# A change to a kernel

A Trainium2 kernel in raw Bass. Each change is traced through the code before it is run; then its result is given, and at the end why.

## The inputs

From the reference program:

~~~python
D_MODEL = 1024
BATCH = 1
SEQ = 512
DEPTH = 2
DEC_BATCH = 8
DEC_SEQ = 16
PAST_LEN = 256
CHUNK = 64
CONV_W = 4
EPS = 1e-6
SSD_HEADS = 16
SSD_HEAD_DIM = 64
SSD_INNER = SSD_HEADS * SSD_HEAD_DIM
SSD_GROUPS = 2
SSD_STATE = 64
SSD_CONV_DIM = SSD_INNER + 2 * SSD_GROUPS * SSD_STATE
LRU_WIDTH = 1024
LRU_BLOCKS = 16
LRU_BLOCK_DIM = LRU_WIDTH // LRU_BLOCKS
LRU_C = 8.0
PEER_HEADS = 8
PEER_KEYS = 128
PEER_EXPERTS = PEER_KEYS * PEER_KEYS
PEER_KEY_DIM = 256
PEER_TOPK = 16
PEER_BLOCK = 128
Z_END = SSD_INNER
XBC_END = Z_END + SSD_CONV_DIM
DT_END = XBC_END + SSD_HEADS
LX_END = DT_END + LRU_WIDTH
LY_END = LX_END + LRU_WIDTH
GS_END = LY_END + D_MODEL
IN_COLS = GS_END + D_MODEL
kernel_name = 'hybrid_ssd_rglru_peer_stream_step'
~~~

The reference program's inputs, by name, type and shape:

~~~text
x_prompt: float32 [1, 512, 1024]
x_sample: float32 [8, 16, 1024]
c_prompt: float32 [1, 1024]
c_sample: float32 [8, 1024]
state_ssd: float32 [2, 8, 16, 64, 64]
state_ssd_conv: float32 [2, 8, 3, 1280]
state_lru: float32 [2, 8, 1024]
state_lru_conv: float32 [2, 8, 3, 1024]
ln1_w: float32 [2, 1024]
ln2_w: float32 [2, 1024]
w_mod: float32 [2, 1024, 6144]
b_mod: float32 [2, 6144]
w_in: float32 [2, 1024, 6416]
ssd_conv_w: float32 [2, 4, 1280]
ssd_conv_b: float32 [2, 1280]
ssd_dt_bias: float32 [2, 16]
ssd_a_log: float32 [2, 16]
ssd_d: float32 [2, 16]
ssd_norm_w: float32 [2, 1024]
lru_conv_w: float32 [2, 4, 1024]
lru_conv_b: float32 [2, 1024]
lru_wa: float32 [2, 16, 64, 64]
lru_ba: float32 [2, 1024]
lru_wx: float32 [2, 16, 64, 64]
lru_bx: float32 [2, 1024]
lru_lambda: float32 [2, 1024]
w_br_ssd: float32 [2, 1024, 1024]
w_br_lru: float32 [2, 1024, 1024]
w_out: float32 [2, 1024, 1024]
peer_wq: float32 [2, 1024, 2048]
peer_k1: float32 [2, 128, 128]
peer_k2: float32 [2, 128, 128]
peer_u: float32 [2, 16384, 1024]
peer_v: float32 [2, 16384, 1024]
final_norm_w: float32 [1024]
~~~

## The kernel

This version passes the check below. Parts that the changes do not touch are left out, as marked.

~~~python
import concourse.bass as bass
from concourse import mybir
from contextlib import ExitStack
F32 = mybir.dt.float32
U32 = mybir.dt.uint32
ALU = mybir.AluOpType
ACT = mybir.ActivationFunctionType
AX = mybir.AxisListType
DEPTH, D, P = 2, 1024, 128
KT = D // P
H = P // 2
SEQ, STREAMS, SLEN = 512, 8, 16
TT = SEQ + STREAMS * SLEN
NT = TT // P
HEADS, HD, NS = 16, 64, 64
CONVC = D + 4 * NS
W = 4
HIST = W - 1
EPS = 1e-6
PH, KEYS, TOPK = 8, 128, 16
PICKS = PH * TOPK
BLOCK = 32
BLOCKS = P // BLOCK
UNITS = PICKS
PAIRS = UNITS // 2
QUADS = UNITS // BLOCKS
Z0, X0, DT0, LX0, LY0, GS0, GL0 = 0, D, D + CONVC, D + CONVC + HEADS, 2 * D + CONVC + HEADS, 3 * D + CONVC + HEADS, \
    4 * D + CONVC + HEADS
NEG = -3.0e38
RING = 8
SLOTS = 4
TILES_E = DEPTH * NT
FIRST, COUNT = (0, 3), (3, 2)
T0 = (0, 3 * P)
NG = (3 * P, 2 * P)
PN = (3 * P, P)
REGIONS = 2 * DEPTH
CUT = (2, 2)
def out_first(r):
    return CUT[r // 2] if r % 2 else 0
def out_count(r):
    return NT - CUT[r // 2] if r % 2 else CUT[r // 2]
TILE0 = [NT * (r // 2) + out_first(r) for r in range(REGIONS)]
ROW = 3 * P
X_AT, L_AT, S_AT = 0, 10 * ROW + 2 * P, 18 * ROW + 4 * P
TZ, TX, TLX, TLY, TGS, TGL, TBS, TBL, TOUT, TWQ, TILES = 0, 8, 18, 26, 34, 42, 50, 58, 66, 74, 90
NW, BA, BX, SCB, SCW, HALVED = 0, 8, 16, 24, 34, 74
# ... lines 48 to 51 left out
def bases(g):
    b = {"N1": 0, "X": 12}
    b["S"] = b["X"] + 13
    b["Z"] = b["S"] + (19 if g == 0 else 15)
    b["LX"] = b["Z"] + 8
    b["LRU"] = b["LX"] + 9
    b["M"] = b["LRU"] + 8
    b["OUT"] = b["M"] + 33
    b["Q"] = b["OUT"] + 18
    b["END"] = b["Q"] + 22
    b["N2"], b["QE"] = b["OUT"] + 9, b["Q"] + 18
    return b
BASE = [bases(r % 2) for r in range(REGIONS)]
LENGTH = [BASE[r]["END"] for r in range(REGIONS)]
FINAL = 8
EARLY = 2
def norm_of(n):
    return n + (n >= 2 * EARLY)
def part(n, early):
    if n == 2 * EARLY:
        return (n, 0, 2 * P) if early else (n + 1, 2 * P, 3 * P)
    return norm_of(n), 0, P * out_count(n // 2) if n % 2 else NG[n // 2 % 2]
MOD_AT = {**{c: c for c in range(4)}, **{BASE[0]["X"] + c: 4 + c for c in range(8)}, **{BASE[0]["Z"] + c: 12 + c for c in range(12)}}
SHARE = {"N1": 4, "X": 14, "S": 11, "Z": 18, "LX": 17, "LRU": 24, "M": 17, "OUT": 18, "N2": 3, "Q": 24, "QE": 6}
def share(r, i):
    if r >= REGIONS:
        return 1
    if r == EARLY and i < BASE[r]["X"]:
        return 2
    name = max((BASE[r][name], name) for name in SHARE if BASE[r][name] <= i)[1]
    tiles = out_count(r) if i >= BASE[r]["M"] else COUNT[r % 2]
    return SHARE[name] * (0.75 if tiles == 2 and name not in ("S", "N1", "N2") else 1)
TAKE_OUT, TURN_OUT, ADD = (2, 3), (3, 5), (4, 6)
TURN_H, COPY_H = ((5, 6), (8, 11)), ((6, 7), (9, 12))
def around(s, p):
    if s == TILES_E:
        return BLOCKS * s - 1, None, p
    e, block, quad, place = segment(s, 2 * p)
    i = 2 * p // length(s)
    past = BLOCKS * s + block - 1 if i > BLOCKS * (passes(s) - 1) or s and i == 0 else None
    after = (s, (block + 1) % BLOCKS) if i + 1 < BLOCKS * passes(s) else (s + 1, 0) if s + 1 < TILES_E else None
    return past, after, place // 2
def plan():
# ... lines 95 to 103 left out
    def window(pairs, steps, at, till):
        total, past, n = sum(share(*s) for s in steps), 0, 0
        for q, pair in enumerate(pairs):
            first = n
            while n < len(steps) and (q + 1 >= till or (past + share(*steps[n]) / 2) * (till - at) <= total * (q + 1 - at)):
                past += share(*steps[n])
                n += 1
            out.append((pair, steps[first:n]))
        assert n == len(steps)
    def pairs_of(*tiles):
        return [(s, p) for s in tiles for p in range(PAIRS)]
    def steps_of(r):
        return [(r, i) for i in range(LENGTH[r])]
    half = [BASE[r]["Q"] + 14 for r in range(REGIONS)]
    first = fresh + pairs_of(1)
    window(first[:-2], steps_of(1)[:half[1]], 0, len(first) - 2)
    window(first[-2:] + pairs_of(2)[:12], steps_of(1)[half[1]:], 0, 12)
    window(pairs_of(2)[12:50], [], 0, 1)
    window(pairs_of(2)[50:], [(EARLY, i - BASE[EARLY]["X"]) for i in range(BASE[EARLY]["X"])], 1, 13)
    window(pairs_of(3, 4)[:124], steps_of(2)[:half[2]], 9, 124)
    window(pairs_of(3, 4)[124:] + pairs_of(5)[:12], steps_of(2)[half[2]:], 0, 14)
    last = TILE0[3]
    free = pairs_of(*range(5, last))[12:]
    window(free[:-2], steps_of(3)[:half[3]], 0, len(free) - 2)
    window(free[-2:] + pairs_of(last)[:12], steps_of(3)[half[3]:], 0, 12)
    window(pairs_of(*range(last, 9))[12:16 + PAIRS * (8 - last)], [], 0, 1)
    window(pairs_of(8)[16:], [(REGIONS + t, i) for t in range(3) for i in range(FINAL)], 0, 44)
# ... lines 131 to 133 left out
    for i in range(FINAL):
        out.append((None, [(REGIONS + 4, i)]))
    return out
PLAN = plan()
def weight_positions():
    pos, n = {}, 0
    for r in range(REGIONS):
        for name, count in (("X", 10), ("Z", 8), ("LX", 8), ("LRU", 16), ("M", 32), ("OUT", 8), ("Q", 16)):
            pos[r, name] = n
            n += count
    return pos
POS = weight_positions()
LOADS = 98
def loads_in(r, i):
    return sum(each for name, count, each in (("X", 10, 1), ("Z", 8, 1), ("LX", 8, 1), ("LRU", 8, 2), ("M", 32, 1), ("OUT", 8, 1), ("Q", 16, 1))
               if 0 <= i - BASE[r][name] < count)
PER = {"zeroed": 2, "sampled": 2, "modset": 3, "zscaled": 8, "xfill": 18, "conved": 18, "tapped": 18, "kept": 18, "xth": 10, "silued": 10, "acb": 2, "ea": 2, "seg": 4, "e": 4, "w": 2, "y": 2, "ys": 2,
# ... lines 151 to 157 left out
       "tail_t": 7, "tail_c": 7,
       "q_taken": 16, "qturn": 1, "scores": 8, "p0": 1, "q_ex_in": 4, "q_ex_out": 4,
       "mod_main": 1, "mod_row": 1, "mod_sum": 1, "mod_add": 1}
CONSTS = 14
WRITTEN = DEPTH * 192
def same_group(s):
    return s % NT not in (CUT[s // NT] - 1, NT - 1)
def within(s):
    return sum(1 for u in range(s + 1) if same_group(u))
def choice_at(t):
    return PAIRS * (t - 1) + {1: 30, 3: 14, 4: -20, 6: 30, 8: 16, 9: 16}.get(t, 8)
def choice(s, p):
    for t in (s + 1, s + 2):
        if t < TILES_E and same_group(t - 1) and 0 <= PAIRS * s + p - choice_at(t) <= 28:
            return t, PAIRS * s + p - choice_at(t)
    return None, None
def passes(s):
    return 2 if s in TILE0 else 1
def length(s):
    return QUADS // passes(s)
def segment(s, u):
    i, place = divmod(u, length(s))
    h, block = divmod(i, BLOCKS)
    return BLOCKS * sum(passes(t) for t in range(s)) + i, block, h * length(s) + place, place
def spreads(s):
    return BLOCKS * BLOCKS * sum(passes(t) for t in range(s + 1))
def state_loads(l, i):
    return sum(1 for u in range(DEPTH) for v in range(16) if (u, v) <= (l, i) and v % 5 == i % 5)
def state_stores(l, j):
    return sum(1 for u in range(DEPTH) for v in range(8) if (u, v) <= (l, j) and (8 + v) % 5 == (8 + j) % 5)
def chosen(r):
    return PH * sum(out_count(u) for u in range(r))
def build(nc, a):
    ctx = ExitStack()
    with ctx:
        def sb(name, shape, dt=F32):
            return ctx.enter_context(nc.sbuf_tensor(name, shape, dt))
        def sem(name):
            return ctx.enter_context(nc.semaphore(name))
        gathered = [sem(f"gathered_{n}") for n in range(RING)]
        wready = [sem(f"weight_ready_{s}") for s in range(SLOTS)]
        mod_in = [sem(f"mod_in_{s}") for s in range(4)]
        state_in = [sem(f"state_in_{s}") for s in range(5)]
        state_out = [sem(f"state_out_{s}") for s in range(5)]
        written = sem("written")
        tails_out = sem("tails_out")
        loaded = {n: sem("loaded_" + n) for n in ("x", "vec", "c", "keys", "hist", "wdt")}
        consts = sem("consts")
        U = {n: sem("setup_" + n) for n in ("c", "exp", "ax", "vectors")}
        projected = sem("projected")
        S = {n: sem(n) for n in PER}
        E = {n: sem("peer_" + n) for n in ("ready", "spread", "dots", "gelu", "wgt", "diag", "used", "osb", "h_turned", "h_rows",
                                           "o_turned", "o_read", "exp_in", "exp_out")}
        F = {n: sem("final_" + n) for n in ("sq", "sum", "mean", "root", "y", "turned", "copied")}
        stepped = sem("dve_step")
        def at(name, n, i=0):
            return n * PER[name] + i + 1
        xT = sb("xT", [P, KT, TT])
        hT = sb("hT", [P, KT, TT])
        ring = sb("ring", [P, RING, 2 * D])
        wslot = sb("wslot", [P, SLOTS, D])
        hrow = sb("hrow", [P, 2, D])
        osb = sb("osb", [P, 2, 2 * P])
        blend8 = sb("blend8", [P, KT, BLOCK])
        diag = sb("diag", [P, RING, BLOCK])
        hid, gel, wgt = (sb(n, [P, 2 * RING]) for n in ("hid", "gel", "wgt"))
        picked = sb("picked", [P, 2, BLOCKS, 2, QUADS])
        units = sb("units", [P, 2, BLOCKS, 2, QUADS])
        best = sb("best", [P, 3, PH, 4 * TOPK])
        best0 = sb("best0", [P, 4 * TOPK])
        both = sb("both", [P, 2, TOPK * TOPK])
        cand, ccut = both[:, 0:1, :], both[:, 1:2, :]
        cut = ccut.rearrange("p o (s k) -> p (o s) k", s=2)
        sums = sb("sums_of", [P, 2, TOPK])
        places = sb("places", [P, 2, TOPK], U32)
        parts = sb("parts", [P, 2, 2 * TOPK], U32)
# ... lines 234 to 245 left out
        after = [sb(f"after{s}", [P, P]) for s in range(2)]
# ... lines 247 to 264 left out
        RM = 13440
        region = sb("region", [P, RM])
        psum = ctx.enter_context(nc.psum_tensor("psum", [P, 8, 512], F32))
        def bank(b, n=1):
            return psum[:, b:b + n, :].rearrange("p b c -> p (b c)")
        def room(lo, *shape):
            n = 1
            for s in shape:
                n *= s
            assert lo + n <= RM, (lo, n)
            v = region[:, lo:lo + n]
            if len(shape) == 2:
                return v.rearrange("p (a b) -> p a b", a=shape[0])
            if len(shape) == 3:
                return v.rearrange("p (a b c) -> p a b c", a=shape[0], b=shape[1])
            return v
        def b16(ap, n=SLEN):
            return ap.unsqueeze(len(ap.shape)).to_broadcast([*ap.shape, n])
        def picks_of(s, j):
            return picked[:, s % 2, j % BLOCKS:j % BLOCKS + 2, 0, j // BLOCKS * TOPK:(j // BLOCKS + 1) * TOPK].bitcast(U32)
        def gate_of(s, j):
            return picked[:, s % 2, j % BLOCKS:j % BLOCKS + 2, 1, j // BLOCKS * TOPK:(j // BLOCKS + 1) * TOPK]
        def gates_of(s):
            return picked[:, s % 2, :, 1, :].rearrange("p r (h k) -> p r h k", h=2)
        den8 = den[:].rearrange("p (r h) -> p r h", h=2)
        def by_stream(v):
            return v.rearrange("p (b t) -> p b t", t=SLEN)
        def rows_at(lo, n, first, last):
            return room(lo, n, ROW)[:, :, first * P:last * P]
        class Mixing:
            def __init__(self, g):
                N = NG[g]
# ... lines 297 to 327 left out
            def streams(self, v):
                return v[:, HIST + self.PN:self.pad].rearrange("p (b t) -> p b t", b=STREAMS)
        class Output:
            def __init__(self, r):
                first, n = out_first(r), out_count(r)
                N = n * P
# ... lines 334 to 343 left out
        G = (Mixing(0), Mixing(1))
        O = [Output(r) for r in range(REGIONS)]
        def of_norm(n):
            return O[n // 2] if n % 2 else G[n // 2 % 2]
        cin = room(0, KT, 9)
        def mod_row(c):
            return room(RM - 512, 512)
        mod_slab = ring[:].rearrange("p n c -> p (n c)").rearrange("p (s c) -> p s c", s=4)
        fin_sq, fin_rs, fin_y = room(0, KT, P), room(1024, P), room(2048, D)
        with nc.Block() as block:
            @block.sync
            def _(sp):
                n = 0
                def load(src, size=D):
                    nonlocal n
                    if n >= SLOTS:
                        sp.wait_ge(projected, n - SLOTS + 1)
                    sp.dma_start(wslot[:, n % SLOTS, 0:size], src).then_inc(wready[n % SLOTS], 16)
                    n += 1
                def tile(l, i):
                    return a["w_tiles"].rearrange("l t p c -> p (l t) c")[:, l * TILES + i, :]
                def mod_chunk(c):
                    if c >= 4:
                        sp.wait_ge(S["mod_main"], c - 3)
                    sp.dma_start(mod_slab[:, c % 4, :], a["w_modt"].rearrange("l c p k -> p (l c) k")[:, c, :]).then_inc(mod_in[c % 4], 16)
# ... lines 369 to 373 left out
                def small_ones(l):
                    if l:
                        sp.wait_ge(S["dt_mm"], 2 * l)
                        sp.wait_ge(S["xfill"], at("xfill", 2 * l - 1, 17))
                    sp.dma_start(wdt[:], a["w_dt"].rearrange("p (l c) -> p l c", l=DEPTH)[:, l, :]).then_inc(loaded["wdt"], 16)
                    sp.dma_start(histT[:], a["histories"].rearrange("p (l j c) -> p l j c", l=DEPTH, j=18)[:, l, :, :]).then_inc(loaded["hist"], 16)
                def keys(l):
                    if l:
                        sp.wait_ge(S["scores"], at("scores", 2 * l - 1, 7))
                    sp.dma_start(kT[:], a["keys"].rearrange("p (l i k) -> p l i k", l=DEPTH, i=2)[:, l, :, :]).then_inc(loaded["keys"], 16)
                def states(l, loads):
                    lay = G[1]
                    for i in loads:
                        slot = i % 5
                        if i >= 5:
                            if i - 5 < 8:
                                sp.wait_ge(S["yoff"], at("yoff", l, i - 5))
                            else:
                                sp.wait_ge(state_out[slot], 16 * state_stores(l, i - 13))
                        name = "states_t" if i < 8 else "states_n"
                        sp.dma_start(lay.states[:, slot, :], a[name].rearrange("l i p c -> p (l i) c")[:, l * 8 + i % 8, :])\
                          .then_inc(state_in[slot], 16)
                def weights():
                    for r in range(REGIONS):
                        l, g = divmod(r, 2)
                        if g == 0:
                            small_ones(l)
                        for j in range(10):
                            yield load(tile(l, TX + j))
                            if r == 0 and j == 3:
                                for c in range(4, 8):
                                    mod_chunk(c)
                            if r == 0 and 4 <= j < 8:
                                mod_chunk(4 + j)
                        if r == 0:
                            for c in range(12, 16):
                                mod_chunk(c)
                        for j in range(8):
                            if g and j == 4:
                                states(l, range(13))
                            yield load(tile(l, TZ + j))
                            if r == 0 and j >= 4:
                                mod_chunk(12 + j)
                        for j in range(8):
                            yield load(tile(l, TLX + j))
                            if r == 0 and j < 4:
                                mod_chunk(20 + j)
                            if g and j < 3:
                                states(l, (13 + j,))
                        for j in range(8):
                            yield load(tile(l, TLY + j))
                            yield load(a["w_gate"].rearrange("l k p c -> p (l k) c")[:, l * KT + j, :], 2 * P)
                        for j in range(8):
                            for first in (TGS, TBS, TGL, TBL):
                                yield load(tile(l, first + j))
                        if g == 0:
                            keys(l)
                        for j in range(8):
                            yield load(tile(l, TOUT + j))
                        for j in range(16):
                            yield load(tile(l, TWQ + j))
                def spread(s, h):
                    sp.wait_ge(E["ready"], sum(passes(t) for t in range(s)) + h + 1)
                    if s >= 2:
                        sp.wait_ge(E["wgt"], (s - 1) * UNITS)
                    c = slice(h * length(s), (h + 1) * length(s))
                    for block in range(BLOCKS):
                        for r in range(BLOCKS):
                            sp.dma_start(units[r * BLOCK:(r + 1) * BLOCK, s % 2, block, :, c],
                                         picked[block * BLOCK:(block + 1) * BLOCK, s % 2, r, :, c]).then_inc(E["spread"], 16)
                ahead, taken = weights(), 0
                for e, steps in PLAN:
                    while n < min(taken + SLOTS, REGIONS * LOADS):
                        next(ahead)
                    t, place = choice(*e) if e else (None, None)
                    if place == 28:
                        spread(t, 0)
                    for r, i in steps:
                        if r < REGIONS:
                            taken += loads_in(r, i)
                            if passes(TILE0[r]) == 2 and i == BASE[r]["Q"] + 13:
                                spread(TILE0[r], 0)
                            if i == BASE[r]["Q"] + 21:
                                spread(TILE0[r], passes(TILE0[r]) - 1)
                for _ in ahead:
                    pass
            @block.gpsimd
            def _(pool):
                n = 0
                def put(ins):
                    nonlocal n
                    ins.then_inc(consts, 1)
                    n += 1
                put(pool.memset(ident[:], 1.0))
                put(pool.memset(ones[:], 1.0))
                put(pool.memset(stream_of[:], 1.0))
                put(pool.memset(cT[:], 0.0))
                put(pool.iota(iota16[:], [[1, TOPK]], base=0, channel_multiplier=0, allow_small_or_imprecise_dtypes=True))
                pool.wait_ge(consts, n)
                put(pool.affine_select(out=ident[:], in_=ident[:], compare_op=ALU.is_equal, fill=0.0, base=0,
                                       pattern=[[-1, P]], channel_multiplier=1))
                for s in range(2):
                    put(pool.affine_select(out=upto[s][:], in_=ones[:], compare_op=ALU.is_ge, fill=0.0, base=0,
                                           pattern=[[1, P]], channel_multiplier=-1))
                    put(pool.affine_select(out=after[s][:], in_=ones[:], compare_op=ALU.is_ge, fill=0.0, base=-1,
                                           pattern=[[-1, P]], channel_multiplier=1))
                put(pool.affine_select(out=stream_of[:], in_=stream_of[:], compare_op=ALU.is_ge, fill=0.0, base=0,
                                       pattern=[[-SLEN, STREAMS]], channel_multiplier=1))
                pool.wait_ge(consts, n)
                put(pool.affine_select(out=stream_of[:], in_=stream_of[:], compare_op=ALU.is_ge, fill=0.0,
                                       base=SLEN - 1, pattern=[[SLEN, STREAMS]], channel_multiplier=-1))
                put(pool.affine_select(out=upto[1][:], in_=upto[1][:], compare_op=ALU.is_ge, fill=0.0, base=0,
                                       pattern=[[-SLEN, STREAMS], [0, SLEN]], channel_multiplier=1))
                put(pool.affine_select(out=after[1][:], in_=after[1][:], compare_op=ALU.is_ge, fill=0.0,
                                       base=SLEN - 1, pattern=[[SLEN, STREAMS], [0, SLEN]], channel_multiplier=-1))
                pool.wait_ge(consts, n)
                assert n == CONSTS, n
                table = a["peer_uv"].rearrange("l e d -> (l e) d")
                for s in range(TILES_E):
                    for u in range(UNITS):
                        if u == 0:
                            pool.wait_ge(E["spread"], 16 * (spreads(s) - BLOCKS * BLOCKS * (passes(s) - 1)))
                        elif passes(s) == 2 and u == UNITS // 2:
                            pool.wait_ge(E["spread"], 16 * spreads(s))
                        unit = s * UNITS + u
                        n = unit % RING
                        _, block, quad, _ = segment(s, u)
                        if unit >= RING:
                            pool.wait_ge(E["used"], unit - RING + 1)
                        pool.indirect_dma_start(ring[:, n, :], None, table,
                                                bass.IndirectOffsetOnAxis(ap=units[:, s % 2, block, 0, quad:quad + 1].bitcast(U32), axis=0))\
                            .then_inc(gathered[n], 16)
            @block.tensor
            def _(pe):
                def ready(n):
                    pe.wait_ge(wready[n % SLOTS], 16 * (n // SLOTS + 1))
                def project(n, src, out):
                    ready(n)
                    for k in range(KT):
                        last = pe.matmul(out, wslot[:, n % SLOTS, k * P:(k + 1) * P], src(k), start=k == 0, stop=k == KT - 1)
                    last.then_inc(projected, 1)
                def normed(lay):
                    return lambda k: hT[:, k, lay.t0:lay.t0 + lay.N]
                def norm(n, i, squares, early=False):
                    lay = of_norm(n)
                    m, lo, hi = part(n, early)
                    for k in range(KT):
                        if i == squares[k] + 1:
                            pe.wait_ge(S["sq"], at("sq", m, k))
                            if k == 0 and n > 1 and n % 2 == 0:
                                r = n // 2
                                pe.wait_ge(S["p0"], chosen(r))
                            elif k == 0 and n % 2:
                                if lay.sample:
                                    pe.wait_ge(S["tail_c"], at("tail_c", n // 4, 6))
# ... lines 529 to 531 left out
                def modulation(c):
                    if c == 12:
                        pe.wait_ge(S["state"], at("state", 0, 3))
                    if c:
                        pe.wait_ge(S["mod_row"], c)
                    pe.wait_ge(mod_in[c % 4], 16 * (c // 4 + 1))
                    for kk in range(2):
                        for q in range(4):
                            w = mod_slab[:, c % 4, (2 * q + kk) * 512:(2 * q + kk + 1) * 512]
                            last = pe.matmul(bank(5)[32 * q:32 * q + 32, :], cT[:, 2 * q + kk, :], w, start=kk == 0, stop=kk == 1)
                    last.then_inc(S["mod_main"], 1)
                def modulation_sum(c):
                    pe.wait_ge(S["mod_row"], c + 1)
                    if c:
                        pe.wait_ge(S["mod_add"], c)
                    for d in range(4):
                        last = pe.matmul(bank(6)[:, d * 9:d * 9 + 9], mod_row(c)[:, d * P:(d + 1) * P], pick32[:, 0:9], start=True, stop=True)
                    last.then_inc(S["mod_sum"], 1)
                def steps_of_dt(lay, u, k):
                    return pe.matmul(bank(7)[:, u * HEADS:(u + 1) * HEADS], hT[:, k, lay.t0 + u * P:lay.t0 + (u + 1) * P],
                                     wdt[:, k * HEADS:(k + 1) * HEADS], start=k == 0 and u == 0, stop=k == KT - 1, skip_group_check=True)
                def x_stage(r, i):
# ... lines 554 to 572 left out
                    if 0 <= i < 10:
                        if i >= 2:
                            pe.wait_ge(S["xfill"], at("xfill", r, i - 2))
                        elif r:
                            pe.wait_ge(S["q_taken"], at("q_taken", r - 1, 14 + i))
                        project(POS[r, "X"] + i, normed(lay), bank(3 + i % 2)[:, 0:lay.N])
                def front(r, u):
# ... lines 580 to 592 left out
                    cb(0).then_inc(S["cb0"], 1)
                    def turn_x(half):
                        if u:
                            pe.wait_ge(S["ys"], at("ys", l * 4 + FIRST[g] + u - 1, half))
                        for k in range(4 * half, 4 * half + 4):
                            pe.transpose(bank(3, 2)[:, k * P:(k + 1) * P], lay.xbc[:, k, tok], ident[:])
# ... lines 599 to 699 left out
                def ssd_stage(r, i):
                    for u in range(COUNT[r % 2]):
                        ssd_tile(r, u, i - 6 * u)
# ... lines 703 to 719 left out
                def lx_stage(r, i):
                    lay = G[r % 2]
                    if 0 <= i < 8:
                        if i < 2:
                            pe.wait_ge(S["zg"], at("zg", r, 6 + i))
                        else:
                            pe.wait_ge(S["xfill"], at("xfill", r, 10 + i - 2))
                        project(POS[r, "LX"] + i, normed(lay), bank(3 + i % 2)[:, 0:lay.N])
# ... lines 728 to 782 left out
                def out_stage(r, i):
                    lay = O[r]
                    if 0 <= i < 8:
                        if i == 0:
                            pe.wait_ge(S["merged"], at("merged", r, 7))
                            pe.wait_ge(S["mg"], at("mg", r, 14))
                        elif i == 1:
                            pe.wait_ge(S["m1"], at("m1", r, 7))
                        else:
                            pe.wait_ge(S["x_new"], at("x_new", r, i - 2))
                        project(POS[r, "OUT"] + i, lambda k: lay.mixed[:, k, :], bank(3 + i % 2)[:, 0:lay.N])
                def q_stage(r, i):
# ... lines 795 to 813 left out
                    if 3 <= i < 19 and i % 2:
                        j = (i - 3) // 2
                        if j == 0:
                            pe.wait_ge(loaded["keys"], 16 * (l + 1))
                            pe.wait_ge(E["h_rows"], 2)
                        if j == 1:
                            pe.wait_ge(S["mean"], at("mean", norm_of(2 * r + 1)))
# ... lines 821 to 831 left out
                def final(t, i):
                    if i == 1:
# ... lines 834 to 838 left out
                        for k in range(KT):
                            last = pe.matmul(bank(7)[:, 0:P], ones[:], fin_sq[:, k, :], start=k == 0, stop=k == KT - 1)
                        last.then_inc(F["sum"], 1)
                    if i == 5:
                        pe.wait_ge(F["y"], t + 1)
# ... lines 844 to 870 left out
                def values(pair):
                    s, p = divmod(pair, PAIRS)
                    for u in (2 * p, 2 * p + 1):
# ... lines 874 to 876 left out
                        if place == 0 and BLOCKS * s + block >= 2 and (quad or block < 2 or passes(s) == 1):
                            pe.wait_ge(E["osb"], BLOCKS * s + block - 1)
                        pe.wait_ge(E["diag"], unit + 1)
                        for c in range(BLOCKS):
                            last = pe.matmul(psum[c * BLOCK:(c + 1) * BLOCK, block % 2, block // 2 * 256:(block // 2 + 1) * 256], diag[:, n, :],
                                             ring[:, n, D + c * 256:D + (c + 1) * 256], start=quad == 0 and block < 2, stop=quad == QUADS - 1,
                                             skip_group_check=True)
                        last.then_inc(E["used"], 1)
                turned = {"o": 0, "h": 0}
                def turn_out(o):
                    pe.wait_ge(E["osb"], o + 1)
                    if o:
                        pe.wait_ge(E["o_read"], o)
                    pe.wait_ge(E["h_rows"], 2 + turned["h"])
                    for h in range(2):
                        last = pe.transpose(bank(2)[:, h * P:(h + 1) * P], osb[:, o % 2, h * P:(h + 1) * P], ident[:])
                    last.then_inc(E["o_turned"], 1)
                    turned["o"] += 1
                def rows_of(k, t, block, out):
                    v = hT[:, k, t * P + block * BLOCK:t * P + (block + 1) * BLOCK]
                    for c in range(BLOCKS):
                        last = pe.matmul(out[c * BLOCK:(c + 1) * BLOCK, :], v, ident[:], start=True, stop=True)
                    return last
                def turn_h(s, block, half):
                    l, t = divmod(s, NT)
                    if turned["o"]:
                        pe.wait_ge(E["o_read"], turned["o"])
                    pe.wait_ge(E["h_rows"], 2 + turned["h"])
                    if s in TILE0 and block == 0 and s and half == 0:
                        r = TILE0.index(s)
# ... lines 907 to 909 left out
                    for k in range(4):
                        last = rows_of(4 * half + k, t, block, bank(2)[:, k * P:(k + 1) * P])
                    last.then_inc(E["h_turned"], 1)
                    turned["h"] += 1
                def pair(s, p):
                    n = s * PAIRS + p - 1
                    if 0 <= n < TILES_E * PAIRS:
                        values(n)
                    past, after, place = around(s, p)
                    if past is not None and place == TURN_OUT[passes(s) == 1]:
                        turn_out(past)
                    for half in range(2):
                        if after and place == TURN_H[passes(s) == 1][half]:
                            turn_h(*after, half)
# ... lines 924 to 932 left out
            def _(act):
                def norm(n, i, squares, mean, early=False):
# ... lines 935 to 938 left out
                    for k in range(KT):
                        if i == squares[k]:
# ... lines 941 to 944 left out
                            elif k == 0 and r >= 2:
                                act.wait_ge(E["o_read"], BLOCKS * (FIRST[r % 2] + hi // P + NT * (l - 1)))
                            act.activation(lay.sq4[:, k % 4, 0:hi - lo], x(k), ACT.Square).then_inc(S["sq"], 1)
                    if i == mean + 1:
# ... lines 949 to 959 left out
                def modulation(c):
                    act.wait_ge(S["mod_main"], c + 1)
                    if c:
                        act.wait_ge(S["mod_sum"], c)
                    if c == 12:
                        act.wait_ge(S["state"], at("state", 0, 3))
                    act.activation(mod_row(c), bank(5), ACT.Copy).then_inc(S["mod_row"], 1)
# ... lines 967 to 987 left out
                def tap(r, j, x, acc):
# ... lines 989 to 991 left out
                    NY = lay.pad - HIST
# ... lines 993 to 1068 left out
                def ssd_stage(r, i):
                    for u in range(COUNT[r % 2]):
                        ssd_tile(r, u, i - 6 * u)
# ... lines 1072 to 1088 left out
                def lx_stage(r, i):
                    lay = G[r % 2]
                    if 1 <= i < 9:
                        if i == 1 and lay.sample:
                            act.wait_ge(written, r // 2 * 192 + 32)
                        elif i == 1:
                            act.wait_ge(S["zeroed"], at("zeroed", r // 2, 1))
                        fill(r, 10 + i - 1, lay.lpad, lay.lacc)
# ... lines 1097 to 1155 left out
                def q_stage(r, i):
                    l, g = divmod(r, 2)
                    lay, s = O[r], TILE0[r]
                    if i == 1 and r == 0:
                        act.wait_ge(S["qturn"], 1)
                        for half in range(2):
                            act.activation(hrow[:, 0, half * 512:(half + 1) * 512], bank(5 + half), ACT.Copy).then_inc(E["h_rows"], 1)
                    if 1 <= i < 17:
                        n = i - 1
# ... lines 1165 to 1174 left out
                def final(t, i):
                    if i == 0:
                        act.wait_ge(E["o_read"], BLOCKS * (NT + t + 1))
                        if t:
                            act.wait_ge(F["sum"], t)
                        act.activation(fin_sq, xT[:, :, t * P:(t + 1) * P], ACT.Square).then_inc(F["sq"], 1)
                    if i == 3:
                        act.wait_ge(F["mean"], t + 1)
                        act.activation(fin_rs, fin_rs, ACT.Sqrt).then_inc(F["root"], 1)
                    if i == 6:
# ... lines 1185 to 1187 left out
                        for half in range(2):
                            act.activation(fin_y[:, half * 512:(half + 1) * 512], bank(3 + half), ACT.Copy).then_inc(F["copied"], 1)
                    if i == 7:
                        act.wait_ge(F["copied"], 2 * t + 2)
# ... lines 1192 to 1210 left out
                def diagonals(s, p):
                    v = slice(2 * p % 16, 2 * p % 16 + 2)
                    _, block, quad, _ = segment(s, 2 * p)
                    last = s * UNITS + 2 * p + 2
                    act.wait_ge(E["dots"], last)
                    act.activation(gel[:, v], hid[:, v], ACT.Gelu_apprx_tanh).then_inc(E["gelu"], 1)
                    act.wait_ge(E["gelu"], last // 2)
                    for u in range(2):
                        c = (2 * p + u) % 16
                        act.activation(wgt[:, c:c + 1], gel[:, c:c + 1], ACT.Copy, scale=units[:, s % 2, block, 1, quad + u:quad + u + 1])\
                           .then_inc(E["wgt"], 1)
                    for pick in (last - 2, last - 1):
                        act.wait_ge(E["wgt"], pick + 1)
                        if pick >= RING:
                            act.wait_ge(E["used"], pick - RING + 1)
                        act.activation(diag[:, pick % RING, :], pick32[:], ACT.Copy, scale=wgt[:, pick % 16:pick % 16 + 1])\
                           .then_inc(E["diag"], 1)
                def take_out(o):
                    s, block = divmod(o, BLOCKS)
                    act.wait_ge(E["used"], s * UNITS + UNITS - (BLOCKS - 1 - block) * length(s))
                    if o >= 2:
                        act.wait_ge(E["o_turned"], o - 1)
                    act.activation(osb[:, o % 2, :], psum[:, block % 2, block // 2 * 256:(block // 2 + 1) * 256], ACT.Copy).then_inc(E["osb"], 1)
                copied = [0]
                def h_row(s, p, half):
                    e = segment(s, 2 * p)[0]
                    act.wait_ge(E["h_turned"], copied[0] + 1)
                    first = s * UNITS + 2 * p // length(s) * length(s)
                    if first:
                        act.wait_ge(E["dots"], first)
                    act.activation(hrow[:, (e + 1) % 2, half * 512:(half + 1) * 512], bank(2), ACT.Copy).then_inc(E["h_rows"], 1)
                    copied[0] += 1
                def pair(s, p):
# ... lines 1244 to 1275 left out
                for slot in range(5):
                    act.wait_ge(state_out[slot], 16 * sum(1 for l in range(DEPTH) for j in range(8) if (8 + j) % 5 == slot))
            @block.vector
            def _(dve):
                steps_done = 0
                def st(ins):
                    nonlocal steps_done
                    ins.then_inc(stepped, 1)
                    steps_done += 1
                def settle():
                    dve.wait_ge(stepped, steps_done)
# ... lines 1287 to 1331 left out
                def modulation(c):
# ... lines 1333 to 1342 left out
                    if i == 5:
                        v = modE[:, l, 4 * i - 4:4 * i + 4, :]
                        dve.tensor_scalar(v, v, 0.5, None, ALU.mult).then_inc(S["modset"], 1)
                    dve.wait_ge(S["modset"], l * 3 + (i >= 3) + (i >= 5) + (i >= 9))
                def convolve(r, j, xpad, acc):
                    l, g = divmod(r, 2)
                    lay = G[g]
                    NY = lay.pad - HIST
# ... lines 1351 to 1480 left out
                def ssd_stage(r, i):
                    for u in range(COUNT[r % 2]):
                        ssd_tile(r, u, i - 6 * u)
# ... lines 1484 to 1507 left out
                def lx_stage(r, i):
                    lay = G[r % 2]
                    if i == 0 and not lay.sample:
                        dve.memset(lay.lpad[:, :, 0:HIST], 0.0).then_inc(S["zeroed"], 1)
                    if 1 <= i < 9:
                        convolve(r, 10 + i - 1, lay.lpad, lay.lacc)
# ... lines 1514 to 1601 left out
                def kept(s, j):
                    l, t = divmod(s, NT)
                    v = best0[:] if s in TILE0 else best[:, t - 1 - (t > CUT[l]), j, :]
                    v = v.rearrange("p (f k) -> p f k", f=4)
                    return v[:, 0:2, :], v[:, 2:4, :].bitcast(U32)
                def best_keys(s, j, src):
                    val, key = kept(s, j)
                    top16(src.rearrange("p (s k) -> p s k", s=2), cut, val, key, 2)
                    dve.sem_inc(S["p0"], 1)
                def sum_up(s, j):
                    val, key = kept(s, j)
                    shape = [P, 1, TOPK, TOPK]
                    st(dve.tensor_copy(keyf[:, :, j % 2, :], key))
                    st(dve.tensor_tensor(cand.rearrange("p h (a b) -> p h a b", a=TOPK),
                                         val[:, 0:1, :].unsqueeze(3).to_broadcast(shape),
                                         val[:, 1:2, :].unsqueeze(2).to_broadcast(shape), ALU.add))
                    settle()
                    top16(cand, ccut, sums[:, j % 2:j % 2 + 1, :], places[:, j % 2:j % 2 + 1, :], 1)
                def look_up(q):
                    if q == 0:
                        flat = places[:].rearrange("p h k -> p (h k)")
                        st(dve.tensor_scalar(parts[:, 0, :], flat, 4, None, ALU.logical_shift_right))
                        st(dve.tensor_scalar(parts[:, 1, :], flat, TOPK - 1, None, ALU.bitwise_and))
                        settle()
                        st(dve.tensor_copy(partf[:], parts[:]))
                        settle()
                    eq = both[:].rearrange("p h (k a) -> p (h k) a", a=TOPK)
                    st(dve.tensor_tensor(eq, partf[:, q, :].unsqueeze(2).to_broadcast([P, 2 * TOPK, TOPK]),
                                         iota16[:].unsqueeze(1).to_broadcast([P, 2 * TOPK, TOPK]), ALU.is_equal))
                    settle()
                    eq = both[:].rearrange("p h (k a) -> p h k a", a=TOPK)
                    st(dve.tensor_tensor(eq, eq, keyf[:, q, :, :].unsqueeze(2).to_broadcast([P, 2, TOPK, TOPK]), ALU.mult))
                    settle()
                    st(dve.tensor_reduce(partf[:, q, :], both[:].rearrange("p h (k a) -> p (h k) a", a=TOPK), op=ALU.add, axis=AX.X))
                    settle()
                def put(s, j):
                    if s >= 2 and j == 0:
                        dve.wait_ge(E["spread"], 16 * spreads(s - 2))
                    st(dve.scalar_tensor_tensor(partf[:, 0, :], partf[:, 0, :], float(KEYS), partf[:, 1, :], ALU.mult, ALU.add))
                    settle()
                    st(dve.tensor_scalar(picks_of(s, j), partf[:, 0, :].rearrange("p (h k) -> p h k", h=2),
                                         float(s // NT * KEYS * KEYS), None, ALU.add))
                def gates(v, d):
                    st(dve.tensor_reduce(d, v, op=ALU.add, axis=AX.X))
                    settle()
                    st(dve.reciprocal(d, d))
                    settle()
                    st(dve.tensor_tensor(v, v, b16(d, TOPK), ALU.mult))
                    settle()
                def q_stage(r, i):
                    l, g = divmod(r, 2)
                    lay, s = O[r], TILE0[r]
                    def score(j, u):
                        return bank(6)[:, 0:256] if u == 2 else bank(5 + 2 * (j % 2))[:, u * 256:(u + 1) * 256]
                    if 8 <= i < 21 and i % 4 == 0:
                        m = (i - 8) // 4
                        dve.wait_ge(S["q_ex_out"], at("q_ex_out", r, m))
                        gates(gate_of(s, 2 * m), den[:, 2 * m:2 * m + 2])
                        if m == 3 or passes(s) == 2 and m == 1:
                            dve.sem_inc(E["ready"], 1)
                    if 4 <= i < 20:
                        j = (i - 4) // 2
# ... lines 1664 to 1676 left out
                def final(t, i):
                    if i == 2:
                        dve.wait_ge(F["sum"], t + 1)
                        dve.tensor_scalar(fin_rs, bank(7)[:, 0:P], 1.0 / D, EPS, ALU.mult, ALU.add).then_inc(F["mean"], 1)
                    if i == 3:
# ... lines 1682 to 1689 left out
                def mix(r, i):
# ... lines 1691 to 1706 left out
                    q_stage(r, i - b["Q"])
                def dots(s, p):
                    for u in (2 * p, 2 * p + 1):
                        unit = s * UNITS + u
                        n = unit % RING
                        e, _, _, place = segment(s, u)
                        dve.wait_ge(gathered[n], 16 * (unit // RING + 1))
                        if place == 0:
                            dve.wait_ge(E["h_rows"], 2 * e + 2)
                        dve.scalar_tensor_tensor(out=ring[:, n, 0:D], in0=ring[:, n, 0:D], scalar=1.0, in1=hrow[:, e % 2, :],
                                                 op0=ALU.mult, op1=ALU.mult, accum_out=hid[:, u % 16:u % 16 + 1]).then_inc(E["dots"], 1)
                def residual(o):
                    s, block = divmod(o, BLOCKS)
# ... lines 1720 to 1764 left out
                        dve.sem_inc(E["ready"], 1)
# ... lines 1766 to 1778 left out
                settle()
                dve.tensor_scalar(lam, lam, -2.0, None, ALU.mult).then_inc(U["vectors"], 1)
                dve.wait_ge(U["vectors"], 1)
                for e, steps in PLAN:
# ... lines 1783 to 1787 left out
_OUTS = [("y_prompt", (1, SEQ, D)), ("y_sample", (STREAMS, SLEN, D)),
# ... lines 1789 to 1794 left out
    def by_tiles(w, first, n):
        w = w[:, :, first:first + n * P].reshape(DEPTH, KT, P, n, P)
        return w.transpose(0, 3, 2, 1, 4).reshape(DEPTH, n, P, D)
    def columns(v, n):
        return v.reshape(DEPTH, n, P).transpose(2, 0, 1)
# ... lines 1800 to 1831 left out
def kernel(**inputs):
# ... lines 1833 to 1837 left out
    for name, x in layout({n: _np.asarray(v) for n, v in inputs.items()}).items():
        arrays["in_" + name] = x
        args[name] = nc.dram_tensor("in_" + name, x.shape, F32, kind="ExternalInput").ap()
    for name, shape in _OUTS:
        args[name] = nc.dram_tensor("out_" + name, shape, F32, kind="ExternalOutput").ap()
# ... lines 1843 to 1846 left out
~~~

## The check

Each version is built for the chip and then run in the instruction-level simulator with its race detector on. The run must end, and the outputs must be finite and agree with the reference within bounds. A version can fail by a data race, a semaphore race, a deadlock, NaN or inf, wrong values, a read of memory that it has not written, or a refusal by the build. The simulator fills memory that was never written with NaN and refuses most reads of bytes that still belong to an earlier tile. The race detector takes semaphore waits and drains, with what follows from them, as order. Queue order serves between TensorE's matmuls and transposes, except in the row-tile case below; on another engine it does not order a compute instruction's write after an earlier compute instruction's read, whatever the distance. It also counts as data races, when nothing orders them, two engines on one PSUM bank and 32-partition quadrant, reads included; two matmuls from different row tiles of one tiling mode into one bank and quadrant; and two Pool instructions in which different Q7 cores both read or both write the same 16 partitions, the cores being counted from each operand's start partition. A wait on an engine's compute instruction covers its earlier compute instructions. Most reads of SBUF or PSUM bytes last written under another tensor's name are refused, padding included.

## Change 1, to the kernel above

~~~diff
--- before.py
+++ after.py
@@ -179,8 +179,8 @@
     i, place = divmod(u, length(s))
     h, block = divmod(i, BLOCKS)
     return BLOCKS * sum(passes(t) for t in range(s)) + i, block, h * length(s) + place, place
-def spreads(s):
-    return BLOCKS * BLOCKS * sum(passes(t) for t in range(s + 1))
+def spreads(s, h):
+    return (BLOCKS if h == 0 else BLOCKS * BLOCKS) * sum(1 for t in range(s % 2, s + 1, 2) if passes(t) > h)
 def state_loads(l, i):
     return sum(1 for u in range(DEPTH) for v in range(16) if (u, v) <= (l, i) and v % 5 == i % 5)
 def state_stores(l, j):
@@ -206,7 +206,8 @@
         U = {n: sem("setup_" + n) for n in ("c", "exp", "ax", "vectors")}
         projected = sem("projected")
         S = {n: sem(n) for n in PER}
-        E = {n: sem("peer_" + n) for n in ("ready", "spread", "dots", "gelu", "wgt", "diag", "used", "osb", "h_turned", "h_rows",
+        spread_of = [[[sem(f"picks_spread_{s}_{h}_{block}") for block in range(BLOCKS if h == 0 else 1)] for h in range(2)] for s in range(2)]
+        E = {n: sem("peer_" + n) for n in ("ready", "dots", "gelu", "wgt", "diag", "used", "osb", "h_turned", "h_rows",
                                            "o_turned", "o_read", "exp_in", "exp_out")}
         F = {n: sem("final_" + n) for n in ("sq", "sum", "mean", "root", "y", "turned", "copied")}
         stepped = sem("dve_step")
@@ -440,7 +441,7 @@
                     for block in range(BLOCKS):
                         for r in range(BLOCKS):
                             sp.dma_start(units[r * BLOCK:(r + 1) * BLOCK, s % 2, block, :, c],
-                                         picked[block * BLOCK:(block + 1) * BLOCK, s % 2, r, :, c]).then_inc(E["spread"], 16)
+                                         picked[block * BLOCK:(block + 1) * BLOCK, s % 2, r, :, c]).then_inc(spread_of[s % 2][h][0 if h else block], 16)
                 ahead, taken = weights(), 0
                 for e, steps in PLAN:
                     while n < min(taken + SLOTS, REGIONS * LOADS):
@@ -491,13 +492,12 @@
                 table = a["peer_uv"].rearrange("l e d -> (l e) d")
                 for s in range(TILES_E):
                     for u in range(UNITS):
-                        if u == 0:
-                            pool.wait_ge(E["spread"], 16 * (spreads(s) - BLOCKS * BLOCKS * (passes(s) - 1)))
-                        elif passes(s) == 2 and u == UNITS // 2:
-                            pool.wait_ge(E["spread"], 16 * spreads(s))
                         unit = s * UNITS + u
                         n = unit % RING
-                        _, block, quad, _ = segment(s, u)
+                        _, block, quad, place = segment(s, u)
+                        if place == 0 and u != UNITS // 2 + block * length(s) or place == 0 and (passes(s) == 1 or block == 0):
+                            h = u // (UNITS // passes(s))
+                            pool.wait_ge(spread_of[s % 2][h][0 if h else block], 16 * spreads(s, h))
                         if unit >= RING:
                             pool.wait_ge(E["used"], unit - RING + 1)
                         pool.indirect_dma_start(ring[:, n, :], None, table,
@@ -1636,7 +1636,9 @@
                     settle()
                 def put(s, j):
                     if s >= 2 and j == 0:
-                        dve.wait_ge(E["spread"], 16 * spreads(s - 2))
+                        for h in range(passes(s - 2)):
+                            for block in range(1 if h else BLOCKS):
+                                dve.wait_ge(spread_of[s % 2][h][block], 16 * spreads(s - 2, h))
                     st(dve.scalar_tensor_tensor(partf[:, 0, :], partf[:, 0, :], float(KEYS), partf[:, 1, :], ALU.mult, ALU.add))
                     settle()
                     st(dve.tensor_scalar(picks_of(s, j), partf[:, 0, :].rearrange("p (h k) -> p h k", h=2),
~~~

### Trace

1. The hunks, in order.
   - `spreads(s, h)`: now counts DMAs per slot parity and per half. The factor is `BLOCKS` for h == 0 and `BLOCKS * BLOCKS` for h == 1.
   - Semaphores: `spread_of[parity][h][block]` is added, with 4 entries for h == 0 and 1 for h == 1. `"spread"` leaves `E`.
   - SP `spread`: the increment target becomes `spread_of[s % 2][h][0 if h else block]`. The `units` and `picked` accesses stay.
   - Pool gather loop: the two waits on `E["spread"]` become waits at segment starts.
   - DVE `put`: one cumulative wait becomes one wait per semaphore of tile s - 2.

2. Constants. NT = 640/128 = 5, `CUT = (2, 2)`, so `TILE0 = [0, 2, 5, 7]` and TILES_E = 10. `passes` is 2 on those four tiles and 1 on 1, 3, 4, 6, 8, 9. PAIRS = 64, QUADS = 32. `length` is 16 for two passes and 32 for one.

3. Do increments match the targets? For h == 0, each block has four r trips at +16, so each of four semaphores gains 64 per tile.
   - Tile 0: `spreads(0, 0)` = 4*1, target 64. Tile 2: 4*2, target 128. Tile 4: 192. Tile 9 (odd: 1, 3, 5, 7, 9): 20, target 320.
   - For h == 1, all 16 DMAs go to entry 0, +256. `spreads(0, 1)` = 16, target 256. `spreads(2, 1)` = 32, target 512. Odd side: `spreads(5, 1)` counts only 5, target 256. `spreads(7, 1)` counts 5 and 7, target 512.
   - The calls match: non-TILE0 tiles get `spread(t, 0)` at `place == 28`. TILE0 tiles get `spread(..., 0)` at Q+13 and `spread(..., passes - 1)`, that is h = 1, at Q+21. Every target is reached exactly.

4. Does the Pool condition fire where it should? Take tile 0, length 16. Place is 0 at u = 0, 16, 32, 48, 64, 80, 96, 112.
   - At u = 16: block 1, and `u != UNITS // 2 + block * length(s)` compares 16 with 80, so it fires. h = 16 // 64 = 0, entry 1.
   - At u = 0, 32, 48 it fires likewise, entries 0, 2, 3.
   - At u = 64: block 0, the first clause is false, the second has `block == 0`, so it fires with h = 1, entry 0, target 256.
   - At u = 80: block 1, 64 + 16 = 80, first false, second false. No wait, but the wait at 64 took all sixteen DMAs.
   - Tile 1, length 32: u = 0, 32, 64, 96, `passes(s) == 1` makes every one fire, h = u // 128 = 0, entries 0 to 3. At u = 64 the block is 2, so the entry is right.
   No index exceeds the lists: h == 1 always uses entry 0.

5. Are the bytes that a gather reads covered? The offset operand is `units[:, s % 2, block, 0, quad:quad + 1]` over 128 partitions. The four r DMAs of that block write `units[r * BLOCK:(r + 1) * BLOCK, s % 2, block, :, c]`, and their 64 is what is waited for. For tile 0, u = 16: block 1, quads 0..15 are the h == 0 columns. For u = 80, quads 16..31 are the h == 1 columns, covered at u = 64. DMAs of block 2 still in flight during block 1's gathers write another block index, so the bytes are disjoint.

6. ACT reads `units[:, s % 2, block, 1, quad + u:...]` without a wait on the spread. Does it lose its order now that Pool no longer waits for all blocks? `diagonals` waits `E["dots"]` for the pair. `dots` waits `gathered[n]` for the same units. Those gathers follow the Pool wait for their own block. A pair stays within one block because 16 and 32 are even. The DMA writes both entries of the third free index, so the gate column comes with the offset column. The chain stands.

7. Could a partial count be filled by a later tile's DMAs? The Trainium skill's DMA page warns that two DMAs in flight sharing one semaphore can fill an intermediate wait. Here every wait is for the full sum of the DMAs so far issued on that semaphore, provided tile s + 2 cannot start. `spread(s, h)` waits `E["wgt"] >= (s - 1) * UNITS`. For tile 2 that is 128: all weights of tile 0, hence all its gathers, hence the Pool waits for entries 0..3 and the h == 1 wait. For tile 7 it is 768, all of tile 5. The next increments therefore come after Pool's waits.

8. The same question for DVE's waits. `put(s, 0)` waits for tile s - 2's values, and the increments that could exceed them are tile s's. Those wait `E["ready"]` at `sum(passes(t) for t in range(s)) + h + 1`, which DVE raises after tile s's choice, as in `q_stage` with `m == 1` and `m == 3`. The raising for the other tiles is in `pair`, partly left out; the printed `dve.sem_inc(E["ready"], 1)` is there. Tile 2's put waits 64 on four semaphores and 256 on the h == 1 one. Tile 3's waits only the four odd ones for tile 1. Tile 7's waits tile 5: 16*4*3 = 192 and 256. No reuse precedes its wait.

9. Does `put` drop an older h == 1 wait when s - 2 has one pass? For put(4, 0), s - 2 = 2 has two passes, so both are waited. For put(6, 0), s - 2 = 4 has one; tile 2's h == 1 was already waited in put(4, 0). The former total also covered odd tiles when s is even, but `picks_of` and `gate_of` use slot `s % 2` only.

10. Can anything written into `picked` before put's wait have leaned on Pool's former whole-tile wait? The writers are partly left out. Placement answers it: tile 4's choice starts at 64*3 - 20 = 172, pair 44 of tile 2. By pair 44 DVE has passed dots for unit 64, whose gather follows the full h == 1 wait, and all of h == 0's blocks. Tiles 3, 6, 8, 9 choose after every dot of tile s - 2, the last of which implies block 3's wait. TILE0 tiles 5 and 7 choose late in tiles 4 and 6, and tile 2 late in tile 1. The coverage is the same.

11. Could the new waits lock? SP issues the spreads at unchanged points with unchanged waits. Pool now waits for a subset of what it waited for at u = 0. DVE waits for DMAs that the former total also required. No new cycle arises.

12. Semaphore supply: +10 and -1. The Trainium skill gives 256 per NeuronCore, of which some are reserved. The printed names outside `PER` come to about 62, and about 29 of `PER` show; its seven left-out lines hold the rest. Names: the printed uses of `E["spread"]` and `spreads(` are all rewritten with two arguments. No tensor, PSUM access or operand is new.

13. Weighing. The riskiest new access is the gather of block 1 while blocks 2 and 3 are still landing, together with ACT's scale read. `pool.wait_ge(spread_of[s % 2][h][0 if h else block], 16 * spreads(s, h))` closes it. Reuse is closed by the `E["wgt"]` and `E["ready"]` waits in `spread`. The version is forecast to pass, with a small remainder for the semaphore supply and the left-out lines.

Verdict before the run: it passes the check (chance of passing: 93 in 100).

### Result

The version passed the check.

## Why change 1 passed

A near version failed with a semaphore race:

~~~text
SemaphoreRace: SP (I-328) increments semaphore 223:picks_spread_2 from 64 to 80 and is not ordered after Pool (I-1333)'s wait for it >= 64, which can be met by SP (I-305) (incremented it to 16), SP (I-306) (incremented it to 32), SP (I-307) (incremented it to 48), SP (I-308) (incremented it to 64) and also by SP (I-306) (incremented it to 32), SP (I-307) (incremented it to 48), SP (I-308) (incremented it to 64) and this update: on hardware the wait may pass after either.
~~~

From that version to this one:

~~~diff
--- before.py
+++ after.py
@@ -180,6 +180,6 @@
     h, block = divmod(i, BLOCKS)
     return BLOCKS * sum(passes(t) for t in range(s)) + i, block, h * length(s) + place, place
-def spreads(s, half=None):
-    return BLOCKS * (sum(passes(t) for t in range(s)) + (passes(s) if half is None else half + 1))
+def spreads(s, h):
+    return (BLOCKS if h == 0 else BLOCKS * BLOCKS) * sum(1 for t in range(s % 2, s + 1, 2) if passes(t) > h)
 def state_loads(l, i):
     return sum(1 for u in range(DEPTH) for v in range(16) if (u, v) <= (l, i) and v % 5 == i % 5)
@@ -207,5 +207,5 @@
         projected = sem("projected")
         S = {n: sem(n) for n in PER}
-        spread_of = [sem(f"picks_spread_{block}") for block in range(BLOCKS)]
+        spread_of = [[[sem(f"picks_spread_{s}_{h}_{block}") for block in range(BLOCKS if h == 0 else 1)] for h in range(2)] for s in range(2)]
         E = {n: sem("peer_" + n) for n in ("ready", "dots", "gelu", "wgt", "diag", "used", "osb", "h_turned", "h_rows",
                                            "o_turned", "o_read", "exp_in", "exp_out")}
@@ -442,5 +442,5 @@
                         for r in range(BLOCKS):
                             sp.dma_start(units[r * BLOCK:(r + 1) * BLOCK, s % 2, block, :, c],
-                                         picked[block * BLOCK:(block + 1) * BLOCK, s % 2, r, :, c]).then_inc(spread_of[block], 16)
+                                         picked[block * BLOCK:(block + 1) * BLOCK, s % 2, r, :, c]).then_inc(spread_of[s % 2][h][0 if h else block], 16)
                 ahead, taken = weights(), 0
                 for e, steps in PLAN:
@@ -496,6 +496,7 @@
                         n = unit % RING
                         _, block, quad, place = segment(s, u)
-                        if place == 0:
-                            pool.wait_ge(spread_of[block], 16 * spreads(s, u // (UNITS // passes(s))))
+                        if place == 0 and u != UNITS // 2 + block * length(s) or place == 0 and (passes(s) == 1 or block == 0):
+                            h = u // (UNITS // passes(s))
+                            pool.wait_ge(spread_of[s % 2][h][0 if h else block], 16 * spreads(s, h))
                         if unit >= RING:
                             pool.wait_ge(E["used"], unit - RING + 1)
@@ -1636,6 +1637,7 @@
                 def put(s, j):
                     if s >= 2 and j == 0:
-                        for block in range(BLOCKS):
-                            dve.wait_ge(spread_of[block], 16 * spreads(s - 2))
+                        for h in range(passes(s - 2)):
+                            for block in range(1 if h else BLOCKS):
+                                dve.wait_ge(spread_of[s % 2][h][block], 16 * spreads(s - 2, h))
                     st(dve.scalar_tensor_tensor(partf[:, 0, :], partf[:, 0, :], float(KEYS), partf[:, 1, :], ALU.mult, ALU.add))
                     settle()
~~~

The easiest break is the double-pass tile 0. After `spread(0, 0)`, SP issues `spread(0, 1)` after a wait on `E["ready"]` only, because the `E["wgt"]` wait starts at `s >= 2`. No printed wait in `spread` places it after Pool's wait for block 2's first half, and the message shows that nothing else does either.

The near version used `spread_of[block]` for both halves. Its message shows `picks_spread_2` with Pool waiting for 64 and a further increment, 64 to 80. I-305 to I-308 are likely block 2's four first-half DMAs, and I-328 its first second-half DMA. The rule is in the message: the wait may be met by either set. The Trainium skill's DMA page gives the chip reason: engines finish separately, so a later DMA's increments can fill an earlier count.

Here `spread_of[s % 2][h][0 if h else block]` sends second-half increments elsewhere. Each first-half semaphore gains 64 per tile, and the second-half one gains 256 and is waited for in full. Parity separates tile 0 from tile 1, which also has no `E["wgt"]` wait. The same semaphore is next raised by tile s + 2, and `sp.wait_ge(E["wgt"], (s - 1) * UNITS)` puts that after tile s's weights, hence after its gathers and Pool's waits. DVE's wait in `put` comes before the `E["ready"]` that releases those increments.

The trace in hindsight. The forecast was right. Step 7 decided it, with step 3's counts: every wait asks for the full sum issued so far, and tile 2 cannot start its spreads before `E["wgt"]` reaches 128. Step 7 did not spell out that `spread(0, 1)` can overtake Pool's first-half wait, the overlap which the near version's message shows. Steps 8 and 10 rested partly on left-out lines of `pair`, `q_stage` and `plan`, and step 12 on unseen `PER` keys. The simulator pass settles those doubts for the check: no lock, no reuse race and enough semaphores. A chip run is not run.

To carry over. When one DMA semaphore is split to allow earlier waits, list for every wait the next increment on that same semaphore and find what orders it after the wait or after the increments that the wait counts, including the second batch of one tile and the first tiles that skip a guard such as `s >= 2`.
